# A change to a kernel

A Trainium2 kernel in raw Bass. Each change is traced through the code before it is run; then its result is given, and at the end why.

## The inputs

From the reference program:

~~~python
D_MODEL = 1024
BATCH = 1
SEQ = 1024
DEPTH = 2
CTX_LEN = 256
GRID_W = 64
D_BRANCH = D_MODEL // 2
N_EVEN = (DEPTH + 1) // 2
N_ODD = DEPTH // 2
POOL_WINDOWS = (2, 4, 8, 16)
POOL_GROUP = D_BRANCH // len(POOL_WINDOWS)
SHORT_CONV_W = 3
RWKV_HEAD = 64
RWKV_HEADS = D_BRANCH // RWKV_HEAD
D_DECAY_LORA = 32
D_AAA_LORA = 32
D_GATE_LORA = 96
CONF_CONV_W = 31
EVEN_IN = 6 * D_BRANCH
ODD_IN = 8 * D_BRANCH
NORM_EPS = 1e-6
LNX_EPS = 64e-5
CONF_LN_EPS = 1e-5
_first_inputs = first_inputs
_narrow_inputs = first_inputs
DEPTH_2 = 1
N_ATT_HEADS = 8
ATT_HEAD_DIM = 64
ATT_WIDTH = N_ATT_HEADS * ATT_HEAD_DIM
KV_LATENT = 128
IDX_HEADS = 4
IDX_DIM = 64
TOPK_MAX = 256
Q_BLOCK = 128
N_MLP_GROUPS = 8
MLP_GROUP_DIM = 64
MLP_WIDTH = N_MLP_GROUPS * MLP_GROUP_DIM
CHUNK = 128
MIX_WIDTH = ATT_WIDTH + MLP_WIDTH
D_FF = 2816
DEEPNORM_ALPHA = float((2 * DEPTH_2) ** 0.25)
DEEPNORM_BETA = float((8 * DEPTH_2) ** -0.25)
LN_EPS = 1e-5
_first_inputs_2 = second_inputs
def setup_inputs(seed=0):
    out = dict(first_inputs(seed))
    for name, value in second_inputs(seed + 1).items():
        if name != "x":
            out[name + "_2"] = value
    return out
def setup_inputs(seed=0):
    import zlib
    import numpy as np
    out = dict(_drawn_inputs(seed))
    spreads = {}
    factors = {'kv_norm_g_2': 2.745}
    for name, (base, spread) in spreads.items():
        noise = np.random.default_rng([zlib.crc32(name.encode()), seed]).standard_normal(out[name].shape)
        drawn = base * np.exp(spread * noise) if base else spread * noise
        out[name] = __import__('jax').numpy.asarray(drawn.astype(out[name].dtype))
    for name, factor in factors.items():
        out[name] = (out[name] * factor).astype(out[name].dtype)
    return out
~~~

## The kernel

This version passes the check below. Parts that the changes do not touch are left out, as marked.

~~~python
from contextlib import ExitStack, contextmanager
import itertools
import concourse.bass as bass
import numpy as np
from concourse import mybir
P = 128
D = 1024
KD = D // P
SEQ = 1024
CTX = 256
T = SEQ + CTX
DB = 512
JB = DB // P
# ... lines 14 to 27 left out
HALF = 64
# ... lines 29 to 42 left out
        self.base = 0
class Link:
    def __init__(self, eng, sem):
        self.eng, self.sem, self.loop, self.here = eng, sem, 0, 0
    def __call__(self, ins):
        self.here += 1
        ins.then_inc(self.sem.h, 1)
# ... lines 50 to 63 left out
def program(nc, A):
# ... lines 65 to 78 left out
    with root:
        def sb(ctx, name, shape):
            return ctx.enter_context(nc.sbuf_tensor(name, shape, fp32))
        def sem(name):
            return Sem(nc, root, name)
        PS = root.enter_context(nc.psum_tensor("PS", [P, 8 * 512], fp32))
        def bank(b, n=512, at=0):
            return PS[:, b * 512 + at:b * 512 + at + n]
        xT = sb(root, "xT", [P, KD, T])
        vec = sb(root, "vec", [P, NV])
        ident = sb(root, "ident", [P, P])
# ... lines 90 to 109 left out
        o_ready = sem("o_ready")
# ... lines 111 to 173 left out
        with ExitStack() as ctx:
# ... lines 175 to 181 left out
            with nc.Block("setup") as block:
                @block.sync
                def _(sp):
# ... lines 185 to 189 left out
                    sp.dma_start(ident[:, :], A["ident"]).then_inc(consts_in.h, 16)
# ... lines 191 to 237 left out
        class Parts:
            def __init__(self, ctx, name, kt, width):
                self.high = ctx.enter_context(nc.sbuf_tensor(f"{name}_high", [P, kt, width], fp32r))
                self.low = ctx.enter_context(nc.sbuf_tensor(f"{name}_low", [P, kt, width], fp32r))
# ... lines 242 to 245 left out
        class Weights:
            def __init__(self, ctx, name, kt):
                self.raw = sb(ctx, f"{name}_raw", [P, 2, kt, P])
                self.high = ctx.enter_context(nc.sbuf_tensor(f"{name}_wh", [P, 2, kt, P], fp32r))
                self.low = ctx.enter_context(nc.sbuf_tensor(f"{name}_wl", [P, 2, kt, P], fp32r))
            def load(self, sp, n, s, src, kt=None):
                sp.wait_ge(w_low[s].h, w_low[s].base + n)
                sp.dma_start(self.raw[:, s, 0:kt], src).then_inc(w_loaded[s].h, 16)
# ... lines 254 to 282 left out
        class Cut:
# ... lines 284 to 299 left out
            def on_act(self, act):
                for c, (t, w) in enumerate(self.chunks):
                    self.await_chunk(act, c)
                    for k in range(self.kt):
                        high_part(self.parts.high[:, k, t:t + w], self.src[:, k, t:t + w]).then_inc(high_ready.h, 1)
# ... lines 305 to 325 left out
        class Norm(Cut):
# ... lines 327 to 405 left out
            def on_act(self, act):
                for c, (t, w) in enumerate(self.chunks):
                    if self.centre and c in self.late():
                        self.root(act, c)
                    for k in range(KD):
                        act.wait_ge(scaled.h, self.at(scaled) + self.count(c, k))
                        high = self.parts.high[:, k, t:t + w]
                        if self.bias is None:
                            ins = high_part(high, self.t(c, k))
                        else:
                            ins = nc.scalar.activation(high, self.t(c, k), ACT.Identity, bias=self.bias(k, c))
                        ins.then_inc(high_ready.h, 1)
# ... lines 418 to 425 left out
            def on_dve(self, dve):
                for c, (t, w) in enumerate(self.chunks):
# ... lines 428 to 430 left out
                    for k in range(KD):
                        dve.wait_ge(high_ready.h, high_ready.base + self.count(c, k))
                        low, high = self.parts.low[:, k, t:t + w], self.parts.high[:, k, t:t + w]
                        if self.bias is None:
                            ins = low_part(low, self.t(c, k), high)
                        else:
                            ins = nc.vector.scalar_tensor_tensor(low, self.t(c, k), self.bias(k, c), high.bitcast(fp32),
                                                                 ALU.add, ALU.subtract)
                        ins.then_inc(parts_ready.h, 1)
# ... lines 440 to 558 left out
        def deepnorm_update(m, t, w, at, alpha=ALPHA):
            x = xT[:, m, t:t + w]
            return nc.vector.scalar_tensor_tensor(x, x, alpha, PS[:, at:at + w], ALU.mult, ALU.add)
        def in_e_stage(parts, head):
# ... lines 563 to 565 left out
            PW = (SEQ // LINE) * LW + CTX + 16
# ... lines 567 to 587 left out
            with ExitStack() as ctx:
# ... lines 589 to 601 left out
                with nc.Block("in_e") as block:
# ... lines 603 to 666 left out
                    def _(act):
                        def finish(m):
# ... lines 669 to 676 left out
                            elif q == VB:
                                if i:
                                    act.wait_ge(yb_stored.h, yb_stored.base + 16 * i)
                                nc.scalar.activation(yb, psum(m), ACT.Copy).then_inc(evacuated[s].h, 1)
# ... lines 681 to 699 left out
                    def _(dve):
# ... lines 701 to 710 left out
                        def finish(m):
                            i, q = tiles[m]
                            s = m % 2
                            done = evacuated[s].h, evacuated[s].base + m // 2 + 1
                            if q in (U, GC, GB):
                                dve.wait_ge(tile_done[s].h, tile_done[s].base + m // 2 + 1)
                            if q == U:
# ... lines 718 to 721 left out
                                nc.vector.tensor_copy(*tail).then_inc(done[0], 1)
                                dve.wait_ge(*done)
# ... lines 724 to 726 left out
                                src, n, width = pad, 1, PW
                                while n < window:
# ... lines 729 to 731 left out
                                    src, n = win, 2 * n
# ... lines 733 to 742 left out
                            elif q == GC:
# ... lines 744 to 748 left out
                                nc.vector.tensor_tensor(*tail, ALU.mult).then_inc(done[0], 1)
                                dve.wait_ge(*done)
# ... lines 751 to 757 left out
                            elif q == GB:
                                pool_rows(i, 2)
                                nc.vector.tensor_tensor(yb, yb, psum(m), ALU.mult).then_inc(done[0], 1)
                                dve.wait_ge(*done)
                            elif q == ZB:
                                dve.wait_ge(*done)
                                nc.vector.tensor_tensor(yb, yb, sz[:, :], ALU.mult).then_inc(yb_ready.h, 1)
                        def matvec(r):
                            dve.wait_ge(rest_in[r % 2].h, rest_in[r % 2].base + 16 * (r // 2 + 1))
                            for w in range(1 if r >= 24 else 2):
                                ins = nc.vector.tensor_tensor_reduce(
                                    out=junk, in0=slots[:, r % 2], in1=cs[:, w], scale=1.0, scalar=0.0, op0=ALU.mult,
                                    op1=ALU.add, accum_out=rest[:, r, w:w + 1])
                                if w == 0 and r < 24:
                                    link(ins)
                            ins.then_inc(rest_done.h, 1)
# ... lines 774 to 810 left out
        def mix_stage():
# ... lines 812 to 814 left out
            with ExitStack() as ctx:
# ... lines 816 to 850 left out
                with nc.Block("mix") as block:
# ... lines 852 to 871 left out
                    def mixed_to(q, n):
                        at, arr, mus, j = tiles[q]
                        return um[:, n, j, :] if arr is None else zout[:, (q - JB) % ZOUT, :]
                    @block.scalar
                    def _(act):
                        def rest(q):
# ... lines 878 to 887 left out
                            for n, mu in enumerate(mus):
                                nc.scalar.activation(mixed_to(q, n), zin[:, s, 1:PAD_T + 1], ACT.Copy,
# ... lines 890 to 914 left out
                        for n, (lo, hi, f) in enumerate(((0, 64, ACT.Tanh), (64, P, ACT.Copy))):
                            act.wait_ge(M["low_done"], 3)
                            nc.scalar.activation(hid[lo:hi, :], PS[lo:hi, 0:PAD_T], f).then_inc(M["hid_ready"], 1)
# ... lines 918 to 1000 left out
                    def _(pe):
                        pe.wait_ge(loaded.h, loaded.base + 96)
                        for j in range(JB):
                            pe.wait_ge(M["mixed"], 3 * j + 3)
                            for c, (t, w) in enumerate(PAD_CHUNKS):
                                for n in range(2):
                                    lo = 64 * n
                                    nc.tensor.matmul(PS[lo:lo + 64, t:t + w], low1[:, j, lo:lo + 64],
# ... lines 1009 to 1056 left out
        def scan_stage():
            NC = P // HALF
# ... lines 1059 to 1067 left out
            T_V, T_A, T_B, T_K = range(4)
            halves = [slice(0, HALF), slice(HALF, P)]
            with ExitStack() as ctx:
                tin = sb(ctx, "scan_tin", [P, 12, JB, P])
                AR = sb(ctx, "AR", [P, 2, 2, JB, NC, 2, HALF])
                Bc = sb(ctx, "Bc", [P, JB, NC, 2, HALF])
                Kc = sb(ctx, "Kc", [P, JB, NC, 2, HALF])
                Vc = sb(ctx, "Vc", [P, JB, NC, 2, HALF])
# ... lines 1076 to 1082 stand in the diff
                LMK = sb(ctx, "LMK", [P, NC, 2 * JB, P])
                X0 = sb(ctx, "X0", [P, NC, 2 * JB, HALF])
                XT0 = sb(ctx, "XT0", [P, NC, 2 * JB, HALF])
                X = sb(ctx, "X", [P, NC, 2 * JB, HALF])
                XT = sb(ctx, "XT", [P, NC, 2 * JB, HALF])
                TT = sb(ctx, "TT", [P, NC, 2 * JB, HALF])
# ... lines 1089 to 1091 left out
                WT = sb(ctx, "WT", [P, NC, 2, JB, HALF])
                ST = sb(ctx, "ST", [P, 2, JB, HALF])
                osb = sb(ctx, "osb", [P, 2, JB, P])
                reset = sb(ctx, "reset", [P, JB, P])
                masks = sb(ctx, "masks", [P, M_LEVELS + 2 * (LEVELS - 1), HALF])
                names = ("cum_ready", "exp_ready", "prepared", "v_ready", "transposed", "tok_ready", "products", "masked",
                         "t_done", "t_ready", "x_done", "x_ready", "xt_done", "xt_ready", "akv_done", "akv_ready",
                         "wt_done", "wt_ready", "uv_done", "uv_ready", "sa_done", "sa_ready", "r_done", "u_done", "st_ready",
                         "o_done")
# ... lines 1101 to 1106 left out
                def tokens(c, d):
                    return halves[own_half(c, d)]
# ... lines 1109 to 1115 left out
                with nc.Block("scan") as block:
                    @block.sync
                    def _(sp):
# ... lines 1119 to 1121 left out
                        to = tin[:, :].rearrange("p f j t -> p (f j) t")
                        def load_turn(fwd, bwd):
                            for lo, hi, at, t in ((0, 6, 0, fwd), (6, 10, 0, bwd), (10, 12, 6, bwd)):
                                sp.dma_start(to[:, lo * JB:hi * JB, :],
                                             flat_in[:, at * JB:(at + hi - lo) * JB, t:t + P])\
# ... lines 1127 to 1134 left out
                    def _(dve):
                        link = Link(dve, dve_step)
                        link(nc.vector.memset(ST[:, :, :, :], 0.0))
# ... lines 1138 to 1147 left out
                        def prepare(g, p):
# ... lines 1149 to 1177 left out
                            for d in range(2):
                                f = lambda q: tin[:, 6 * d + q]
                                part = Kc[:, :].rearrange("p j c d t -> p (j c d t)")[:, d * 512:d * 512 + 512]\
# ... lines 1181 to 1186 left out
                            for d in range(2):
                                dve.wait_ge(S["exp_ready"], g * 2 + (d + 1))
                                for c in ((slice(0, NC),), (1, 0))[d]:
                                    q = c if d == 0 else 1 - c
                                    f = lambda x: x.rearrange("p j (q t) -> p j q t", q=NC)[:, :, q]
                                    nc.vector.tensor_tensor(Kc[:, :, c, d], f(tin[:, 6 * d + k_]), f(cum[:, d]),
                                                            ALU.mult)
                                    nc.vector.tensor_tensor(Bc[:, :, c, d], f(tin[:, 6 * d + aa]), f(cum[:, d]),
                                                            ALU.mult)
                                    yield
                                    nc.vector.scalar_tensor_tensor(AR[:, p, 0, :, c, d], f(tin[:, 6 * d + kk]), -1.0,
                                                                   f(E1[:, d]), ALU.mult, ALU.mult)
                                    last = nc.vector.tensor_tensor(AR[:, p, 1, :, c, d], f(tin[:, 6 * d + r]),
                                                                   f(cex[:, d]), ALU.mult)
                                last.then_inc(S["prepared"], 1)
# ... lines 1202 to 1204 left out
                        def body(g, p, out):
# ... lines 1206 to 1210 left out
                            def decayed(dst, c, b):
                                dst = dst[:, c].rearrange("p u (q t) -> p (u q) t", q=2)
                                src = PS[:, b * 512:(b + 2) * 512].rearrange("p (u t) -> p u t", t=HALF)
                                for q, m in ((0, M_STRICT), (1, M_INCL)):
                                    ins = nc.vector.copy_predicated(
                                        dst[:, q::2], masks[:, m].unsqueeze(1).to_broadcast([P, 2 * JB, HALF])
                                        .bitcast(mybir.dt.int32), src[:, q::2])
                                return ins
                            def pairs_turned(c, b):
                                src = PS[:, b * 512:(b + 2) * 512].rearrange("p (u t) -> p u t", t=HALF)
                                return nc.vector.copy_predicated(
                                    XT0[:, c], masks[:, M_PAIR_T].unsqueeze(1).to_broadcast([P, 2 * JB, HALF])
                                    .bitcast(mybir.dt.int32), src[:, 0::2])
                            def pairs(h):
                                dst = X0[:, :].rearrange("p c (h j) t -> p c h j t", h=2)[:, :, h]
                                src = bank(2 + h).rearrange("p (c j t) -> p c j t", c=NC, j=JB)
                                m = masks[:, M_PAIR].unsqueeze(1).unsqueeze(1).to_broadcast([P, NC, JB, HALF])
                                return nc.vector.copy_predicated(dst, m.bitcast(mybir.dt.int32), src)
# ... lines 1229 to 1237 left out
                            for lv in range(1, LEVELS + 1):
                                for c in range(NC):
                                    dve.wait_ge(S["t_done"], g * T_DONE + (2 + 2 * c if lv == 1 else
                                                                           4 + 8 * (lv - 2) + 4 * c + 4))
                                    if lv == 1:
                                        m = masks[:, M_QUAD].unsqueeze(1).to_broadcast([P, 2 * JB, HALF])
                                        ins = nc.vector.tensor_tensor(
                                            TT[:, c], bank(2 + 2 * c).rearrange("p (u t) -> p u t", t=HALF), m,
                                            ALU.mult)
                                    else:
# ... lines 1248 to 1250 left out
                                        ins = nc.vector.tensor_tensor(
                                            TT[:, c].rearrange("p (h j) t -> p h j t", h=2),
                                            by_head(two_banks(2 + 2 * c, 256)), m, ALU.mult)
                                    ins.then_inc(S["t_ready"], 1)
# ... lines 1255 to 1261 left out
                            for c in range(NC):
# ... lines 1263 to 1271 left out
                                st = ST[:, :, :, :]
# ... lines 1273 to 1276 left out
                                nc.vector.tensor_tensor(st, st, factor.unsqueeze(3).to_broadcast([P, 2, JB, HALF]),
                                                        ALU.mult).then_inc(S["st_ready"], 1)
# ... lines 1279 to 1281 left out
                    def _(act):
                        link = Link(act, act_step)
                        def exponentials(g, p, d):
                            act.wait_ge(S["cum_ready"], g * 2 + (d + 1))
                            link(nc.scalar.activation(E1[:, d], cex[:, d], ACT.Exp, scale=-EXP_HALF))
                            yield
                            link(nc.scalar.activation(cex[:, d], cum[:, d], ACT.Exp, scale=-EXP_HALF))
                            yield
                            nc.scalar.activation(cum[:, d], cum[:, d], ACT.Exp, scale=EXP_HALF)
# ... lines 1291 to 1299 stand in the diff
                            def move(dst, src, done, n, ready):
# ... lines 1301 to 1311 stand in the diff
                                    xt_n = g * XT_DONE + (8 * (lv - 1) + 4 * c + 4)
                                    if lv == 1:
                                        move(flat(X, c), bank(2 + 2 * c), "x_done", g * X_DONE + (2 + 2 * c), "x_ready")
                                        act.wait_ge(S["xt_done"], xt_n)
                                        nc.scalar.activation(by_head(XT)[:, 0], bank(6 + c, 256), ACT.Copy)
                                        nc.scalar.activation(by_head(XT)[:, 1], bank(3 + 2 * c, 256), ACT.Copy)\
                                            .then_inc(S["xt_ready"], 1)
                                    elif lv < LEVELS:
                                        move(by_head(X), two_banks(2 + 2 * c, 256), "x_done",
                                             g * X_DONE + (4 + 8 * (lv - 2) + 4 * c + 4), "x_ready")
                                        move(flat(XT, c), bank(6 + c), "xt_done", xt_n, "xt_ready")
                                    else:
                                        move(by_head(XT), two_banks(2 + 2 * c, 256), "xt_done", xt_n, "xt_ready")
                                    if lv == 2:
                                        move(flat(AKV, c), bank(c), "akv_done", g * (2 * NC) + (2 * c + 2), "akv_ready")
                                    if lv in (3, 4):
                                        for _ in range(2):
                                            next(exps[lv - 3], None)
                                for e in exps[0:max(lv - 2, 0)]:
                                    for _ in e:
                                        pass
                            for c in range(NC):
# ... lines 1334 to 1350 stand in the diff
                                act.dma_start(scan_out[d][:, :, t:t + P], osb[:, d]).then_inc(scan_stored.h, 16)
                        all_turns(body)
                        link.end()
                        act.wait_ge(scan_stored.h, scan_stored.base + 32 * MAIN_TURNS)
                    @block.gpsimd
                    def _(pool):
                        def join_values(g):
                            pool.wait_ge(scan_in_sem.h, g * LOADS + (scan_in_sem.base + LOADS))
                            for d in range(2):
                                for c in range(NC):
                                    nc.gpsimd.tensor_copy(Vc[:, :, c, d], tin[:, 6 * d + 2, :, tokens(c, d)])\
                                        .then_inc(S["v_ready"], 1)
                        join_values(0)
                        def body(g, p, out):
                            if g != LAST:
                                join_values(g + 1)
# ... lines 1367 to 1391 stand in the diff
                                    ins = nc.tensor.matmul(bank(b + h, P, j * P)[dp], src[hp, j, c, d],
                                                           AR[hp, p, :, j, c, d], start=True, stop=True)
                                    if j == JB - 1:
                                        ins.then_inc(S[done], 1)
                            def lower_products():
                                for c in range(NC):
                                    for j, h, d in units:
                                        hp, dp = halves[h], halves[d]
                                        ins = nc.tensor.matmul(bank(2 + h, HALF, (c * JB + j) * HALF)[dp],
                                                               AR[hp, p, 0, j, c, d], Bc[hp, j, c, d], start=True,
                                                               stop=True)
                                        if c == NC - 1 and j == JB - 1:
                                            ins.then_inc(S["products"], 1)
                            def within(b, lhsT, rhs_, done):
                                for j, h, d in units:
                                    u, dp = unit_at(j, h), halves[d]
                                    ins = nc.tensor.matmul(bank(b, HALF, u * HALF)[dp], lhsT[dp, u], rhs_(dp, u, j, h),
                                                           start=True, stop=True)
                                    if j == JB - 1 and h == 1:
                                        ins.then_inc(S[done], 1)
                            def spread(place, src, lhsT, rhs_, done):
                                for j, h, d in units:
                                    u, at = unit_at(j, h), halves[src(h, d)]
                                    b, n, to = place(h, d)
                                    ins = nc.tensor.matmul(bank(b, HALF, (n + j) * HALF)[halves[to]], lhsT[at, u],
                                                           rhs_[at, u], start=True, stop=True)
                                    if j == JB - 1:
                                        ins.then_inc(S[done], 1)
                            same = lambda h, d: d
                            crossed = lambda h, d: d ^ h
                            def t_products(lv, c):
                                if lv == 1:
                                    pe.wait_ge(S["masked"], g * BANKS_FREED + (2 + c))
                                    within(2 + 2 * c, LMB[:, c, :, 0:HALF], lambda dp, u, j, h: X0[dp, c, u], "t_done")
# ... lines 1426 to 1430 left out
                            def x_products(lv, c):
                                if lv == 1:
                                    pe.wait_ge(S["masked"], g * BANKS_FREED + 3)
                                    if c == 0:
                                        pe.wait_ge(S["tok_ready"], g * 8 + 8)
# ... lines 1436 to 1438 left out
                                if lv == 1:
                                    within(2 + 2 * c, XT0[:, c], lambda dp, u, j, h: TT[dp, c, u], "x_done")
                                    spread(lambda h, d: ((6 + c, 3 + 2 * c)[h], 0, d ^ h), same, TT[:, c], XT0[:, c],
                                           "xt_done")
                                elif lv < LEVELS:
                                    spread(lambda h, d: (2 + 2 * c + h, 0, d), crossed, XT[:, c], TT[:, c], "x_done")
# ... lines 1445 to 1455 stand in the diff
                            decayed_products(0, Kc, 0, "products")
                            t_products(1, 1)
                            x_products(1, 0)
                            pe.wait_ge(S["masked"], g * BANKS_FREED + 4)
                            decayed_products(1, Kc, 0, "products")
                            x_products(1, 1)
                            for lv in range(2, LEVELS + 1):
                                for c in range(NC):
                                    t_products(lv, c)
                                if lv == 2:
                                    for c in range(NC):
# ... lines 1467 to 1492 stand in the diff
                                    if not first_turn:
                                        pe.wait_ge(S["st_ready"], g * NC)
                                else:
                                    pe.wait_ge(S["st_ready"], g * NC + c)
                                for j, h, d in units:
                                    hp, dp = halves[h], halves[d]
                                    ins = nc.tensor.matmul(bank(h, HALF, j * HALF)[dp], WT[hp, c, d, j], ST[hp, d, j],
                                                           start=True, stop=True)
# ... lines 1501 to 1529 stand in the diff
            stored[0].base += 32 * MAIN_TURNS
            o_ready.base += 4 * MAIN_TURNS
        def rwkv_out_stage(yT):
            OF, OB, R, K, V, A0, A1, G, Z = range(9)
            ZC_AT = 16
            with ExitStack() as ctx:
# ... lines 1536 to 1543 left out
                with nc.Block("rwkv_out") as block:
                    @block.sync
                    def _(sp):
                        sp.dma_start(head_ones[:, :], A["head_ones"]).then_inc(heads_in_place.h, 16)
                        for j in range(JB):
# ... lines 1549 to 1557 left out
                            for n, src in enumerate(srcs):
                                sp.dma_start(tin[:, s, n], src).then_inc(slot_in[s].h, 16)
# ... lines 1560 to 1626 left out
        def in_o_stage(parts, head):
# ... lines 1628 to 1646 left out
            with ExitStack() as ctx:
# ... lines 1648 to 1652 left out
                with nc.Block("in_o") as block:
# ... lines 1654 to 1658 left out
                    def _(pe):
# ... lines 1660 to 1672 left out
                        def sums(banks, x, done, wait):
                            for c, (t, w) in enumerate(MAIN_CHUNKS):
# ... lines 1675 to 1678 left out
                                last.then_inc(done.h, 1)
# ... lines 1680 to 1741 left out
                    def _(dve):
                        def taps():
                            for j in range(JB):
# ... lines 1745 to 1747 left out
                                done = 1
                                for tap in range(TAPS):
# ... lines 1750 to 1754 left out
                                    dve.wait_ge(conv_done.h, conv_done.base + TAPS * j + done)
# ... lines 1756 to 1758 left out
                                    done += 1
# ... lines 1760 to 2004 left out
        def mixer_stage(mT, head):
# ... lines 2006 to 2031 left out
            with ExitStack() as mixer:
# ... lines 2033 to 2078 left out
                with ExitStack() as ctx:
# ... lines 2080 to 2103 left out
                    with nc.Block("in_2") as block:
# ... lines 2105 to 2122 left out
                        def _(pe):
# ... lines 2124 to 2135 left out
                            def unit(u):
# ... lines 2137 to 2141 left out
                                hp = slice(h % 2 * 64, h % 2 * 64 + 64)
# ... lines 2143 to 2145 left out
                            def sums(banks, x, count, ready, need, done):
                                for c, (t, w) in enumerate(MAIN_CHUNKS):
# ... lines 2148 to 2151 left out
                                    last.then_inc(done, 1)
# ... lines 2153 to 2172 left out
                            for m in range(2, n_tiles):
# ... lines 2174 to 2196 left out
                                if m in MIX_AFTER:
                                    first = MIX_AFTER[m][0] == 0
                                    if first:
                                        pe.wait_ge(S["v_ready"], 8)
# ... lines 2201 to 2208 left out
                        def _(act):
# ... lines 2210 to 2243 left out
                            for m, _ in enumerate(steps):
# ... lines 2245 to 2252 left out
                                if m == VAR_AFTER:
# ... lines 2254 to 2257 left out
                                    for c, (t, w) in enumerate(MAIN_CHUNKS):
                                        for j in range(4):
                                            act.wait_ge(S["v_scaled"], 4 * c + j + 1)
                                            x = vz[:, j, t:t + w]
                                            nc.scalar.activation(x, x, ACT.Identity, bias=v("gmlp_ln_b_2", j))\
                                                .then_inc(S["v_ready"], 1)
# ... lines 2264 to 2274 left out
                        def _(dve):
# ... lines 2276 to 2278 left out
                            def add_unit(u):
# ... lines 2280 to 2282 left out
                                if h == 0:
                                    ins = nc.vector.tensor_scalar(out, rl[:, u % 4, 0:w], wis[:, b, 0:1], None, ALU.mult)
                                else:
                                    ins = nc.vector.scalar_tensor_tensor(out, rl[:, u % 4, 0:w], wis[:, b, h:h + 1], out,
                                                                         ALU.mult, ALU.add)
                                ins.then_inc(S["unit_summed"], 1)
# ... lines 2289 to 2304 left out
                            for m, _ in enumerate(steps):
                                if m == 3:
                                    dve.wait_ge(S["mx_loaded"], 16 * 5)
                                    ws = scratch(4, 4).rearrange("p k (g t) -> p k g t", g=2)
                                    for g in range(2):
                                        ins = nc.vector.tensor_tensor(ws[:, :, g, :], ws[:, :, g, :],
                                                                      tri.unsqueeze(1).to_broadcast([P, 4, P]),
                                                                      ALU.mult)
                                    ins.then_inc(S["ws_masked"], 1)
# ... lines 2314 to 2371 left out
                osb = sb(mixer, "att_rescaled_o", [P, 2, DB])
# ... lines 2373 to 2395 left out
                with nc.Block("attention") as block:
# ... lines 2397 to 2402 left out
                    def _(pe):
# ... lines 2404 to 2443 left out
                        for h in range(NH):
                            hp = slice(h % 2 * 64, h % 2 * 64 + 64)
# ... lines 2446 to 2470 left out
                    def _(act):
# ... lines 2472 to 2475 left out
                        def turned(n):
                            p = n // 2
                            if p >= 2:
                                act.wait_ge(S["a_latent"], p - 1)
                            for t, k0, count in steps_of(n):
                                act.wait_ge(S["a_transposed"], t + 1)
                                nc.scalar.activation(pT[:, p % 2, k0:k0 + count, n % 2, :],
                                                     bank(4 + t % 2, count * P).rearrange("p (k t) -> p k t", k=count),
                                                     ACT.Copy).then_inc(S["a_turned"], 1)
                        for n in range(STEPS):
# ... lines 2486 to 2507 left out
                            if n % 2 == 1 and 0 <= (n - 3) // 2 < PAIRS:
# ... lines 2509 to 2512 left out
                                nc.scalar.activation(lat[:, p % 2].rearrange("p h t -> p (h t)"),
                                                     bank(6, 2 * P, p % 2 * 2 * P), ACT.Copy).then_inc(S["a_latcopy"], 1)
# ... lines 2515 to 2639 left out
def constants():
    i = np.arange(P)
    same_head = (i[:, None] // 64 == i[None, :] // 64)
    before = (i[:, None] < i[None, :])
# ... lines 2644 to 2650 left out
    row, col = h[:, None], h[None, :]
    both = lambda m: np.concatenate([m, m.T]) * 1.0
# ... lines 2653 to 2658 left out
    for w in POOL_WINDOWS:
        for length in (LINE, CTX):
            t = np.arange(length)
            lo, hi = np.clip(t - w // 2, 0, length), np.clip(t - w // 2 + w, 0, length)
# ... lines 2663 to 2673 left out
    def tiles(w, order=None):
# ... lines 2675 to 2717 left out
~~~

## The check

Each version is built for the chip and then run in the instruction-level simulator with its race detector on. The run must end, and the outputs must be finite and agree with the reference within bounds. A version can fail by a data race, a semaphore race, a deadlock, NaN or inf, wrong values, a read of memory that it has not written, or a refusal by the build. The simulator fills memory that was never written with NaN and refuses most reads of bytes that still belong to an earlier tile. The race detector takes semaphore waits and drains, with what follows from them, as order. Queue order serves between TensorE's matmuls and transposes, except in the row-tile case below; on another engine it does not order a compute instruction's write after an earlier compute instruction's read, whatever the distance. It also counts as data races, when nothing orders them, two engines on one PSUM bank and 32-partition quadrant, reads included; two matmuls from different row tiles of one tiling mode into one bank and quadrant; and two Pool instructions in which different Q7 cores both read or both write the same 16 partitions, the cores being counted from each operand's start partition. A wait on an engine's compute instruction covers its earlier compute instructions. Most reads of SBUF or PSUM bytes last written under another tensor's name are refused, padding included.

## Change 1, to the kernel above

~~~diff
--- before.py
+++ after.py
@@ -1076,7 +1076,7 @@
                 cum = sb(ctx, "cum", [P, 2, JB, P])
                 cex = sb(ctx, "cex", [P, 2, JB, P])
                 E1 = sb(ctx, "E1", [P, 2, JB, P])
-                tok = sb(ctx, "tok", [P, 4, NC, JB, P])
+                tok = sb(ctx, "tok", [P, 2, 4, NC, JB, P])
                 plog = sb(ctx, "plog", [P, 2, 2, 2, JB, NC])
                 fold = sb(ctx, "fold", [P, 2, NC, 2, JB])
                 LMB = sb(ctx, "LMB", [P, NC, 2 * JB, P])
@@ -1291,9 +1291,15 @@
                             yield
                             nc.scalar.activation(fold[:, p, :, d], fold[:, p, :, d], ACT.Exp, scale=-EXP_HALF)\
                                 .then_inc(S["exp_ready"], 1)
+                        def copy_turned(g, p, lo, hi):
+                            for n in range(lo, hi):
+                                act.wait_ge(S["transposed"], g * 8 + (n + 1))
+                                nc.scalar.activation(tok[:, p, n // 2, n % 2].rearrange("p j k -> p (j k)"), bank(6 + n % 2),
+                                                     ACT.Copy).then_inc(S["tok_ready"], 1)
                         for d in range(2):
                             for _ in exponentials(0, 0, d):
                                 pass
+                        copy_turned(0, 0, 0, 8)
                         def body(g, p, out):
                             last = g == LAST
                             exps = [iter(()) if last else exponentials(g + 1, 1 - p, d) for d in range(2)]
@@ -1301,11 +1307,9 @@
                                 act.wait_ge(S[done], n)
                                 nc.scalar.activation(dst, src, ACT.Copy).then_inc(S[ready], 1)
                             flat = lambda x, c: x[:, c].rearrange("p u t -> p (u t)")
-                            for m in range(4):
-                                for c in range(NC):
-                                    n = 2 * m + c
-                                    move(tok[:, m, c].rearrange("p j k -> p (j k)"), bank(n), "transposed",
-                                         g * 8 + (n + 1), "tok_ready")
+                            def keep_turned(lo, hi):
+                                if not last:
+                                    copy_turned(g + 1, 1 - p, lo, hi)
                             for lv in range(1, LEVELS + 1):
                                 for c in range(NC):
                                     by_head = lambda x: x[:, c].rearrange("p (h j) t -> p h (j t)", h=2)
@@ -1334,17 +1338,19 @@
                                 move(WT[:, c].rearrange("p d j t -> p d (j t)"), two_banks(2 + 2 * c, 256), "wt_done",
                                      g * (4 * NC) + (4 * c + 4), "wt_ready")
                                 move(flat(UV, c), bank(6 + c), "uv_done", g * (2 * NC) + (2 * c + 2), "uv_ready")
-                            if out is None:
-                                return
                             if out:
                                 act.wait_ge(scan_stored.h, out * 32 + scan_stored.base)
                             for c in range(NC):
-                                act.wait_ge(S["o_done"], out * (4 * NC) + (4 * c + 4))
-                                for d in range(2):
-                                    b = 4 + 2 * c + d
-                                    nc.scalar.activation(osb[:, d, :, tokens(c, d)],
-                                                         bank(b, 256).rearrange("p (j t) -> p j t", j=JB), ACT.Copy)\
-                                        .then_inc(o_ready.h, 1)
+                                keep_turned(4 * c, 4 * c + 2)
+                                if out is not None:
+                                    act.wait_ge(S["o_done"], out * (4 * NC) + (4 * c + 4))
+                                    for d in range(2):
+                                        nc.scalar.activation(osb[:, d, :, tokens(c, d)],
+                                                             bank(4 + d, 256, c * 256).rearrange("p (j t) -> p j t", j=JB),
+                                                             ACT.Copy).then_inc(o_ready.h, 1)
+                                keep_turned(4 * c + 2, 4 * c + 4)
+                            if out is None:
+                                return
                             act.wait_ge(o_ready.h, o_ready.base + out * 4 + 4)
                             for d in range(2):
                                 t = out * P if d == 0 else out * -P + (SEQ - P)
@@ -1367,25 +1373,24 @@
                         all_turns(body)
                     @block.tensor
                     def _(pe):
+                        def turn_over(g, p, lo, hi):
+                            if lo == 0:
+                                for d in range(2):
+                                    pe.wait_ge(S["prepared"], g * 2 + (d + 1))
+                                pe.wait_ge(S["v_ready"], g * 4 + 4)
+                            for n in range(lo, hi):
+                                m, c = n // 2, n % 2
+                                if n >= 2:
+                                    pe.wait_ge(S["tok_ready"], g * 8 + (n - 1))
+                                for j in range(JB):
+                                    src = (Vc[:, j], AR[:, p, 0, j], Bc[:, j], Kc[:, j])[m][:, c]
+                                    ins = nc.tensor.transpose(bank(6 + n % 2, P, j * P), src.rearrange("p d t -> p (d t)"),
+                                                              ident[:, :])
+                                ins.then_inc(S["transposed"], 1)
+                        turn_over(0, 0, 0, 8)
                         def body(g, p, out):
                             last_turn = g == LAST
                             first_turn = g == 0
-                            for d in range(2):
-                                pe.wait_ge(S["prepared"], g * 2 + (d + 1))
-                            pe.wait_ge(S["v_ready"], g * 4 + 4)
-                            def turned(m, c, j):
-                                return (Vc[:, j], AR[:, p, 0, j], Bc[:, j], Kc[:, j])[m][:, c]\
-                                    .rearrange("p d t -> p (d t)")
-                            for m in range(4):
-                                for c in range(NC):
-                                    b = 2 * m + c
-                                    if m == 1 and c == 0 and not first_turn:
-                                        pe.wait_ge(S["st_ready"], g * NC)
-                                    if m == 2 and c == 0 and out is not None:
-                                        pe.wait_ge(o_ready.h, o_ready.base + out * 4)
-                                    for j in range(JB):
-                                        ins = nc.tensor.transpose(bank(b, P, j * P), turned(m, c, j), ident[:, :])
-                                    ins.then_inc(S["transposed"], 1)
                             def decayed_products(c, src, b, done):
                                 for j, h, d in units:
                                     hp, dp = halves[h], halves[d]
@@ -1445,11 +1450,12 @@
                                     spread(lambda h, d: (6 + c, h * JB, d ^ h), crossed, TT[:, c], XT[:, c], "xt_done")
                                 else:
                                     spread(lambda h, d: (2 + 2 * c + h, 0, d), crossed, TT[:, c], XT[:, c], "xt_done")
-                            pe.wait_ge(S["tok_ready"], g * 8 + 2)
                             decayed_products(0, Bc, 0, "products")
-                            pe.wait_ge(S["tok_ready"], g * 8 + 4)
+                            if not first_turn:
+                                pe.wait_ge(S["st_ready"], g * NC)
                             lower_products()
-                            pe.wait_ge(S["tok_ready"], g * 8 + 6)
+                            if out is not None:
+                                pe.wait_ge(o_ready.h, o_ready.base + out * 4)
                             decayed_products(1, Bc, 4, "products")
                             t_products(1, 0)
                             pe.wait_ge(S["masked"], g * BANKS_FREED + 1)
@@ -1467,26 +1473,26 @@
                                         if c == 0:
                                             pe.wait_ge(S["masked"], g * BANKS_FREED + 5)
                                         within(c, LMK[:, c, :, 0:HALF],
-                                               lambda dp, u, j, h: tok[dp, T_V, c, j, halves[h]], "akv_done")
+                                               lambda dp, u, j, h: tok[dp, p, T_V, c, j, halves[h]], "akv_done")
                                 for c in range(NC):
                                     x_products(lv, c)
-                            def across(b, lhsT, rhs_, done, inc, start=True, stop=True, begin=False):
+                            def across(b, lhsT, rhs_, done, inc, start=True, stop=True, begin=False, at=0):
                                 for j, h, d in units:
                                     hp = halves[h]
-                                    ins = nc.tensor.matmul(bank(b + d, HALF, j * HALF)[hp], lhsT(j, h, d), rhs_(j, h, d),
+                                    ins = nc.tensor.matmul(bank(b + d, HALF, at + j * HALF)[hp], lhsT(j, h, d), rhs_(j, h, d),
                                                            start=start if not begin else j == 0, stop=stop,
                                                            skip_group_check=True)
                                     if inc and j == JB - 1:
                                         ins.then_inc(S[done], 1)
                             for c in range(NC):
                                 pe.wait_ge(S["xt_ready"], g * (2 * LEVELS) + (2 * (LEVELS - 1) + c + 1))
-                                across(2 + 2 * c, lambda j, h, d: tok[halves[d], T_A, c, j, halves[h]],
+                                across(2 + 2 * c, lambda j, h, d: tok[halves[d], p, T_A, c, j, halves[h]],
                                        lambda j, h, d: XT[halves[d], c, unit_at(j, h)], "wt_done", True)
                                 pe.wait_ge(S["akv_ready"], g * NC + (c + 1))
                                 within(6 + c, XT[:, c], lambda dp, u, j, h: AKV[dp, c, u], "uv_done")
                             for c in range(NC):
                                 end = last_turn and c == NC - 1
-                                o_bank = 4 + 2 * c
+                                o_bank = 4
                                 if c == 0:
                                     pe.wait_ge(S["wt_ready"], g * NC + 2)
                                     pe.wait_ge(S["uv_ready"], g * NC + 2)
@@ -1501,29 +1507,35 @@
                                     if j == JB - 1:
                                         ins.then_inc(S["sa_done"], 1)
                                 if out is not None:
+                                    if c:
+                                        pe.wait_ge(o_ready.h, o_ready.base + out * 4 + 2)
                                     for j, h, d in units:
                                         hp = halves[h]
-                                        ins = nc.tensor.matmul(bank(o_bank + d, HALF, j * HALF)[hp], ST[hp, d, j],
+                                        ins = nc.tensor.matmul(bank(o_bank + d, HALF, c * 256 + j * HALF)[hp], ST[hp, d, j],
                                                                AR[hp, p, 1, j, c, d], start=j == 0,
                                                                stop=False, skip_group_check=True)
                                         if j == JB - 1 and d == 1:
                                             ins.then_inc(S["r_done"], 1)
+                                if not last_turn:
+                                    turn_over(g + 1, 1 - p, 4 * c, 4 * c + 2)
                                 if not end:
-                                    across(2, lambda j, h, d: tok[halves[d], T_K, c, j, halves[h]],
-                                           lambda j, h, d: tok[halves[d], T_V, c, j, halves[h]], None, False,
+                                    across(2, lambda j, h, d: tok[halves[d], p, T_K, c, j, halves[h]],
+                                           lambda j, h, d: tok[halves[d], p, T_V, c, j, halves[h]], None, False,
                                            stop=False, begin=True)
                                 pe.wait_ge(S["sa_ready"], g * NC + (c + 1))
                                 if not end:
-                                    across(2, lambda j, h, d: tok[halves[d], T_B, c, j, halves[h]],
+                                    across(2, lambda j, h, d: tok[halves[d], p, T_B, c, j, halves[h]],
                                            lambda j, h, d: SA[halves[d], c, unit_at(j, h)], "u_done", True, start=False)
                                 if out is not None:
                                     pe.wait_ge(S["r_done"], out * (2 * NC) + (2 * c + 2))
-                                    across(o_bank, lambda j, h, d: tok[halves[d], T_V, c, j, halves[h]],
+                                    across(o_bank, lambda j, h, d: tok[halves[d], p, T_V, c, j, halves[h]],
                                            lambda j, h, d: LMK[halves[d], c, unit_at(j, h), HALF:P], None, False,
-                                           start=False, stop=False)
+                                           start=False, stop=False, at=c * 256)
                                     across(o_bank, lambda j, h, d: SA[halves[d], c, unit_at(j, h)],
                                            lambda j, h, d: LMB[halves[d], c, unit_at(j, h), HALF:P], "o_done", True,
-                                           start=False)
+                                           start=False, at=c * 256)
+                                if not last_turn:
+                                    turn_over(g + 1, 1 - p, 4 * c + 2, 4 * c + 4)
                         all_turns(body)
             loaded.base += 32
             slot_in[0].base += LOADS * (LAST + 1)
~~~

### Trace

1. Hunks in order.
- H1: `tok` gains a slot axis, `[P, 2, 4, NC, JB, P]`.
- H2: new ScalarE `copy_turned` waits on `transposed`, copies `bank(6 + n % 2)` into `tok[:, p, n // 2, n % 2]` and increments `tok_ready`; a prologue call covers turn 0.
- H3: the eight `move` calls from banks 0..7 go; `keep_turned` is defined.
- H4: ScalarE tail: `keep_turned` surrounds the `osb` copies, which now read `bank(4 + d, 256, c * 256)`.
- H5: new TensorE `turn_over` transposes into banks 6/7; prologue call; the old transpose loop goes.
- H6: three `tok_ready` waits go; the `st_ready` and `o_ready` waits move.
- H7: `tok` is indexed by `p`; `across` gains `at`; `o_bank = 4`.
- H8: `o_ready` wait for c = 1, column offset `c * 256`, `turn_over(g + 1, ...)` calls.

2. Space. NC = 128 // 64 = 2, JB = 4. `tok` was 4·2·4·128·4 = 16 KiB per partition and becomes 32 KiB. Printed buffers: `xT` 40, `tin` 24, `AR` 16, `Bc`/`Kc`/`Vc` 12, `cum`/`cex`/`E1` 12, `tok` 32, `LMB`/`LMK` 16, five X-type tiles 20, `WT` 4, `ST` 2, `osb` 4, `reset` 2 = 184 KiB. `AKV`, `UV`, `SA` and some root tiles are left out, so the total cannot be formed. The Trainium skill, page "SBUF — State Buffer", gives about 208 KiB usable.

3. Counts. Each `turn_over(g, …)` set increments `transposed` 8 times, each `copy_turned` set increments `tok_ready` 8 times. The prologue brings both to 8; turn g's tail brings them to 8(g+1)+8; the last turn adds none on either engine. `pe.wait_ge(S["tok_ready"], g * 8 + 8)` in `x_products` is already met at the start of turn g. Transpose n ≥ 2 waits for `g * 8 + (n - 1)`, the copy n − 2 out of the same bank: for g = 1, n = 2 it is 9. The ping-pong on banks 6/7 is closed by that line.

4. First transposes of a set (n = 0, 1). These write banks 6/7, whose previous readers are `move(flat(UV, c), bank(6 + c), ...)`. TensorE passed `pe.wait_ge(S["uv_ready"], g * NC + 2)` at c = 0 before reaching `turn_over`. Ordered.

5. Deadlock in the tail? ScalarE, turn g: copies 0,1; wait `o_done` c=0; `osb` copies; copies 2,3; copies 4,5; `o_done` c=1; copies 6,7. TensorE: transposes 0,1; `o_done` c=0; transposes 2,3 (need copies 0,1); at c=1 `o_ready` + 2 (ScalarE reaches it after `o_done` c=0); transposes 4,5 (copies 2,3); `o_done` c=1; transposes 6,7 (copies 4,5 precede ScalarE's `o_done` wait). No cycle between these two. `turn_over` at c=0 also waits for `prepared` 2(g+1)+2. It needs `exp_ready` for g+1, which ScalarE drains by lv = 4, before the tail. `v_ready` comes from Pool's `join_values(g + 1)`. Where VectorE drives `prepare(g + 1)` is left out (lines 1229 to 1271); a cycle through it cannot be shown.

6. Removed waits. The waits `tok_ready` ≥ g·8+2, +4, +6 are gone. They guarded banks 0..5 against ScalarE's `tok` copies, which no longer read those banks. They also made TensorE wait on ScalarE at the top of every turn, after all ScalarE work of turn g−1. What remains at the top: `st_ready` before `lower_products` (banks 2,3) and `o_ready` before `decayed_products(1, Bc, 4, ...)` (banks 4,5).

7. Banks 0,1 at the top. `decayed_products(0, Bc, 0, ...)` follows the previous turn's `sa` results in banks 0,1. TensorE waited `sa_ready` at `g * NC + (c + 1)` for c = 1, which marks their evacuation. The old first transposes into banks 0,1 carried no other wait for these banks. The ScalarE read `bank(c)` for `AKV` is covered by `akv_ready`.

8. Banks 6,7 at the top of turn g. The next TensorE writer is the lv = 1 `spread` into `6 + c`. For c = 0 the line `pe.wait_ge(S["tok_ready"], g * 8 + 8)` precedes it and covers copy 7 from bank 7. `x_products(1, 1)` follows in TensorE program order behind that wait. Closed.

9. Banks 4,5, both halves. At c = 0 TensorE writes columns 0..255; the prior readers are the `WT` move from `two_banks(4, 256)`, covered by `wt_ready` ≥ g·2+2. At c = 1 it writes columns 256..511 of the same bank and quadrants, which would collide with ScalarE's c = 0 read; `pe.wait_ge(o_ready.h, o_ready.base + out * 4 + 2)` orders it. `start=j == 0` clears the written bits of the whole bank on those quadrants, as the Trainium skill, page "PSUM — Partial Sum Buffer", states; data stays and c = 0 is already evacuated. j = 1..3 then overwrite, and the `at=c * 256` passes accumulate. Transposes into banks 6/7 touch no bits of banks 2..5. The top-of-turn wait `out * 4` covers the previous output turn; for the first output turn no earlier `osb` read exists.

10. `tok` slots. ScalarE writes `tok[:, 1 - p]` in turn g's tail; its last readers are TensorE matmuls of turn g−1. The copy waits on `transposed`, incremented by a later TensorE instruction, which covers them. Reads of slot p in turn g come after the `g * 8 + 8` wait; the earlier products read `Bc`, `Kc`, `AR`, `LMB`, `X0`, not `tok`. Every byte of a slot is written: m 0..3 × c 0..1, 512 columns each.

11. Single-buffered sources. `Vc`, `Bc`, `Kc` of turn g+1 are now read earlier, behind `prepared` and `v_ready` for g+1. Their overwrite for g+2: `Kc`/`Bc` were last read by `decayed_products` of g+1, which still follow the transposes on TensorE, so any guard on those covers the transposes. `Vc` is read only by transposes. `join_values(g + 2)` waits only on `scan_in_sem` in the printed lines, so the order runs through the loader's waits (lines 1127 to 1134, left out). The transposes moved earlier on TensorE, so a guard counted on `transposed` or any later TensorE event still covers them, with counts per turn unchanged.

12. `prepared` at the top of a turn. The wait moved into `turn_over` with `lo == 0`, executed for every g (prologue for 0, tail of g−1 otherwise), ahead of the products that read `Bc` and `AR[:, p]`. `AR[:, 1 - p, 0]` is the slot `prepare(g + 1, 1 - p)` writes.

13. Weighing. No printed line shows a fault. The riskiest new access is the c = 1 output matmul into banks 4,5 beside ScalarE's read, closed by `pe.wait_ge(o_ready.h, o_ready.base + out * 4 + 2)`. Left open are VectorE's placement of `prepare` against the tail (deadlock) and 16 KiB more SBUF (refusal). The forecast is a pass.

Verdict before the run: it passes the check (chance of passing: 66 in 100).

### Result

The version passed the check. It also gave the right result on a Trainium2 chip.

## Why change 1 passed

A near version failed with a data race:

~~~text
PsumBankConflict: PSUM bank conflict (core 0): PE WRITE(PS) and the earlier PE WRITE(PS) both use PSUM bank 4, partitions 0-31, and nothing orders them: the earlier instruction is PE instruction #6569 and engine PE is only synchronized with PE instructions through #6528. PSUM collision: two Tensor Engine matmuls from different row tiles (stationary operands at SBUF partitions 0 and 64, tiling mode 64x64) write the same PSUM bank quadrant (partitions 0-63 and 0-63) without ordering. The PE array runs different row tiles of one tiling mode concurrently; on trn2 this is NRT error 1004 (PSUM_COLLISION) at 4 or more fp32 columns per matmul and silently wrong sums at 1-2 columns.
[cut]
~~~

From that version to this one (the hunks that bear on the fault; one other is left out):

~~~diff
--- before.py
+++ after.py
@@ -1479,9 +1477,8 @@
                                 for c in range(NC):
                                     x_products(lv, c)
-                            def across(b, lhsT, rhs_, done, inc, start=True, stop=True, begin=False, packed=False):
+                            def across(b, lhsT, rhs_, done, inc, start=True, stop=True, begin=False, at=0):
                                 for j, h, d in units:
                                     hp = halves[h]
-                                    to = bank(b, HALF, d * 256 + j * HALF) if packed else bank(b + d, HALF, j * HALF)
-                                    ins = nc.tensor.matmul(to[hp], lhsT(j, h, d), rhs_(j, h, d),
+                                    ins = nc.tensor.matmul(bank(b + d, HALF, at + j * HALF)[hp], lhsT(j, h, d), rhs_(j, h, d),
                                                            start=start if not begin else j == 0, stop=stop,
                                                            skip_group_check=True)
@@ -1496,5 +1493,5 @@
                             for c in range(NC):
                                 end = last_turn and c == NC - 1
-                                o_bank = 4 + c
+                                o_bank = 4
                                 if c == 0:
                                     pe.wait_ge(S["wt_ready"], g * NC + 2)
@@ -1511,8 +1508,10 @@
                                         ins.then_inc(S["sa_done"], 1)
                                 if out is not None:
+                                    if c:
+                                        pe.wait_ge(o_ready.h, o_ready.base + out * 4 + 2)
                                     for j, h, d in units:
                                         hp = halves[h]
-                                        ins = nc.tensor.matmul(bank(o_bank, HALF, d * 256 + j * HALF)[hp], ST[hp, d, j],
-                                                               AR[hp, p, 1, j, c, d], start=j == 0 and d == 0,
+                                        ins = nc.tensor.matmul(bank(o_bank + d, HALF, c * 256 + j * HALF)[hp], ST[hp, d, j],
+                                                               AR[hp, p, 1, j, c, d], start=j == 0,
                                                                stop=False, skip_group_check=True)
                                         if j == JB - 1 and d == 1:
@@ -1532,8 +1531,8 @@
                                     across(o_bank, lambda j, h, d: tok[halves[d], p, T_V, c, j, halves[h]],
                                            lambda j, h, d: LMK[halves[d], c, unit_at(j, h), HALF:P], None, False,
-                                           start=False, stop=False, packed=True)
+                                           start=False, stop=False, at=c * 256)
                                     across(o_bank, lambda j, h, d: SA[halves[d], c, unit_at(j, h)],
                                            lambda j, h, d: LMB[halves[d], c, unit_at(j, h), HALF:P], "o_done", True,
-                                           start=False, packed=True)
+                                           start=False, at=c * 256)
                                 if not last_turn:
                                     turn_over(g + 1, 1 - p, 4 * c + 2, 4 * c + 4)
~~~

The risk was packing four outputs into banks 4 and 5. In `across`, `lhsT` starts at `halves[d]` and the output at `halves[h]`, so d selects the row tile.

The near version wrote `bank(b, HALF, d * 256 + j * HALF)` with `o_bank = 4 + c`. At c = 0, h = 0, both d then write bank 4, partitions 0-63, from stationary partitions 0 and 64 with no wait between them. That matches the message. The pair is likely in the first `packed=True` call; the `ST[hp, d, j]` matmuls keep one row tile per output half.

The rule is in the message and in the Trainium skill, page "PSUM — Partial Sum Buffer", which agree: different row tiles of one tiling mode must not write one bank quadrant unordered. These matmuls have 64 columns, so the chip would raise error 1004.

This version keeps `bank(b + d, HALF, at + j * HALF)`: one bank per row tile, c in the columns. Where h ≠ d, the `ST` matmuls (row tile h) still share a quadrant with `across` (row tile d). The `r_done` wait orders them within a chunk. `pe.wait_ge(o_ready.h, o_ready.base + out * 4 + 2)` orders c = 1 after c = 0's matmuls, through `o_done`, and after ScalarE's reads; removing it is not run.

The trace in hindsight. The trace named the right banks and wait but never tested row tiles, the risk the near version exposes. Step 9 decided it, crediting the `o_ready` wait only with ordering ScalarE's read; `b + d` and `r_done` went unexamined.

Step 3 is false in "already met at the start of turn g": transpose 7 waits only for `g * 8 + 6`, so `g * 8 + 8` is a live wait, as step 8 uses it.

Steps 5, 7 and 11 rested on left-out lines; step 2's 184 KiB recounts but is partial. The pass settles both open doubts: no deadlock through `prepare`, and the extra 16 KiB fits.

To carry over. When matmul outputs are repacked into fewer PSUM banks, list for each writer its stationary start partition, bank and output partitions. Two writers from different row tiles of one tiling mode in one bank quadrant need a wait or an explicit drain between them, or separate banks or quadrants.
